# A change to a kernel

A Trainium2 kernel in raw Bass. Each change is traced through the code before it is run; then its result is given, and at the end why.

## The inputs

From the reference program:

~~~python
D_MODEL = 1024
BATCH = 1
SEQ = 1024
DEPTH = 1
GRID_W = 64
D_MIX = D_MODEL
D_ATTN = D_MIX // 2
D_FOUR = D_MIX - D_ATTN
N_HEADS_A = 8
HEAD_DIM = D_ATTN // N_HEADS_A
WIN_H = 8
WIN_W = 16
N_FOUR_GROUPS = 8
FOUR_GROUP_DIM = D_FOUR // N_FOUR_GROUPS
D_PROJ = 3 * D_ATTN + D_FOUR
N_EXPERT_GROUPS = 4
EXPERTS_PER_GROUP = 8
N_EXPERTS = N_EXPERT_GROUPS * EXPERTS_PER_GROUP
TOP_K_FINE = 2
D_EXPERT = D_MODEL // 4
RMS_EPS = 1e-6
kernel_name = "hymba_natten_fnet_hiermoe_encoder"
_drawn_inputs = setup_inputs
def setup_inputs(seed: int = 0) -> dict:
    key = jax.random.key(seed)
    ks = jax.random.split(key, 18)
    f32 = jnp.float32
    nrm = lambda k, shape, s: jax.random.normal(k, shape, f32) * s
    gain = lambda k, shape: 1.0 + 0.05 * jax.random.normal(k, shape, f32)
    return {
        "x": jax.random.normal(ks[0], (BATCH, SEQ, D_MODEL), f32),
        "norm_mix": gain(ks[1], (DEPTH, D_MODEL)),
        "w_in": nrm(ks[2], (DEPTH, D_MODEL, D_PROJ), D_MODEL ** -0.5),
        "rpb": nrm(ks[3], (DEPTH, N_HEADS_A, 2 * WIN_H - 1, 2 * WIN_W - 1), 0.5),
        "w_four": nrm(ks[4], (DEPTH, N_FOUR_GROUPS, FOUR_GROUP_DIM, FOUR_GROUP_DIM), FOUR_GROUP_DIM ** -0.5),
        "b_four": nrm(ks[5], (DEPTH, D_FOUR), 0.02),
        "g_attn_out": gain(ks[6], (DEPTH, D_ATTN)),
        "g_four_out": gain(ks[7], (DEPTH, D_FOUR)),
        "w_out": nrm(ks[8], (DEPTH, D_MIX, D_MODEL), D_MIX ** -0.5),
        "norm_moe": gain(ks[9], (DEPTH, D_MODEL)),
        "w_router_coarse": nrm(ks[10], (DEPTH, D_MODEL, N_EXPERT_GROUPS), D_MODEL ** -0.5),
        "b_router_coarse": nrm(ks[11], (DEPTH, N_EXPERT_GROUPS), 0.01),
        "w_router_fine": nrm(ks[12], (DEPTH, D_MODEL, N_EXPERTS), D_MODEL ** -0.5),
        "b_router_fine": nrm(ks[13], (DEPTH, N_EXPERTS), 0.01),
        "w_gate": nrm(ks[14], (DEPTH, N_EXPERTS, D_MODEL, D_EXPERT), D_MODEL ** -0.5),
        "w_up": nrm(ks[15], (DEPTH, N_EXPERTS, D_MODEL, D_EXPERT), D_MODEL ** -0.5),
        "w_down": nrm(ks[16], (DEPTH, N_EXPERTS, D_EXPERT, D_MODEL), D_EXPERT ** -0.5),
        "norm_final": gain(ks[17], (D_MODEL,)),
    }
def setup_inputs(seed=0):
    import zlib
    import numpy as np
    out = dict(_drawn_inputs(seed))
    spreads = {}
    factors = {'b_router_coarse': 13.188, 'b_router_fine': 4.128}
    for name, (base, spread) in spreads.items():
        noise = np.random.default_rng([zlib.crc32(name.encode()), seed]).standard_normal(out[name].shape)
        drawn = base * np.exp(spread * noise) if base else spread * noise
        out[name] = __import__('jax').numpy.asarray(drawn.astype(out[name].dtype))
    for name, factor in factors.items():
        out[name] = (out[name] * factor).astype(out[name].dtype)
    return out
~~~

## The kernel

This version passes the check below. Parts that the changes do not touch are left out, as marked.

~~~python
import concourse.bass as bass
import concourse.mybir as mybir
import numpy as np
from contextlib import ExitStack
P = 128
T, D = 1024, 1024
NT, KD = T // P, D // P
GRID_W, ROWS = 64, 16
HEADS, DH = 8, 64
WIN_H, WIN_W = 8, 16
DM = 512
NC = DM // P
QR, QC = 8, 16
KR, KC = 12, 32
NK = KR * KC
COL_BASE = (0, 8, 24, 32)
RPB_R, RPB_C = 2 * WIN_H - 1, 2 * WIN_W - 1
FG = 8
HALF = T // 2
NG, NF = 4, 32
EPG = NF // NG
FE = 256
CAP = P
BLOCKS = T // CAP
SLOTS = BLOCKS * NF * CAP
RING = 3
USES = [(NF - r + RING - 1) // RING for r in range(RING)]
SKIP = 1 << 20
EPS = 1e-6
BIG = 1e30
RPB_PAD = 160
RPB_N = HEADS * RPB_R * RPB_C
Z0 = (RPB_R // 2 - 4) * RPB_C - 1
G_LEN = (HEADS - 1) * RPB_R * RPB_C + (KR - 1 + RPB_R // 2) * RPB_C + (KC - 1) + RPB_C // 2 - Z0 + 1
C_ID, C_TRI, C_CC, C_SC = 0, 128, 256, 384
C_IOTA, C_IOTAM, C_GRP, C_SLOT, C_IOTA4, C_ALT = 512, 544, 576, 608, 640, 644
C_N = 648
S_SLOT, S_ROW, S_TILE = 0, P, P + 1
S_N = P + 1 + 2 * NT
# ... lines 40 to 77 left out
def build(nc, io, out):
    f32, f32r, bf16 = mybir.dt.float32, mybir.dt.float32r, mybir.dt.bfloat16
    i32, u32 = mybir.dt.int32, mybir.dt.uint32
    ALU, ACT, AX = mybir.AluOpType, mybir.ActivationFunctionType, mybir.AxisListType
    v_dram = nc.dram_tensor("v_rows", (T, DM), f32).ap()
    rpb_dram = nc.dram_tensor("rpb_padded", (1, RPB_N + 2 * RPB_PAD), f32)
    hn_dram = nc.dram_tensor("hn_rows", (T, D), f32).ap()
    slot_dram = nc.dram_tensor("slot_table", (SLOTS, 2), u32).ap()
    y_dram = nc.dram_tensor("y_rows", (2 * T, D), f32).ap()
# ... lines 87 to 96 left out
    BASE = 16512
    def at(name, kb, shape, dtype=f32):
        return nc.alloc_sbuf_tensor_at(name, shape, dtype, offset=BASE + int(kb * 32) * 32)
    def sem(name):
        return ctx.enter_context(nc.semaphore(name))
    with ctx:
        small = at("small", 0, [P, C_N])
        ident = small[:, C_ID:C_ID + P]
# ... lines 105 to 137 left out
        yT = at("yT", 52, [P, NC, T])
# ... lines 139 to 150 left out
        oT = at("oT", 148, [P, NC, T])
# ... lines 152 to 155 left out
        mT_hi = at("mT_hi", 68, [P, KD, T], f32r)
        mT_lo = at("mT_lo", 100, [P, KD, T], f32r)
        h = at("h", 36, [P, NT, D])
        x_res = at("x_res", 132, [P, 4, 512])
        hn = at("hn", 140, [P, 2, D])
        junk_h = at("junk_h", 148, [P, D])
        g_moe = at("g_moe", 152, [P, D])
        w_r = at("w_r", 156, [P, KD, NG + NF])
        b_r = at("b_r", 207.6, [P, NG + NF])
        fill = at("fill", 158, [P, 512], u32)
        hT = at("hT", 165, [P, 2, KD, P])
        lg = at("lg", 191, [P, NT, NG + NF])
        c_d = at("c_d", 192.2, [P, NT, NG])
        c_e = at("c_e", 192.4, [P, NT, NG])
        c_eq = at("c_eq", 192.6, [P, NT, NG])
        c_cand = at("c_cand", 192.8, [P, NT, NG])
        r8 = at("r8", 193, [P, 12, NT])
        f_m = at("f_m", 176, [P, NT, NF])
        f_eq = at("f_eq", 177, [P, NT, NF])
        f_cand = at("f_cand", 178, [P, NT, NF])
        oh1 = at("oh1", 197, [P, NT, NF])
# ... lines 177 to 215 left out
        bank = [ctx.enter_context(nc.psum_tensor(f"bank{i}", [P, 512], f32)) for i in range(8)]
# ... lines 217 to 220 left out
        HALVES, ONES, WBD_ZERO, ZEROS, ODD_ZERO, TRI = 1, 2, 3, 4, 5, 7
# ... lines 222 to 229 left out
        bm_set, s_done, s_shift, p_set, p_tr, pT_act, pT_dve, pv_done = (
            sem(n) for n in ("bm_set", "s_done", "s_shift", "p_set", "p_tr", "pT_act", "pT_dve", "pv_done"))
        o_inv, o_normed, o_sq, o_rs, o_scaled, o_tr, oT_set = (
            sem(n) for n in ("o_inv", "o_normed", "o_sq", "o_rs", "o_scaled", "o_tr", "oT_set"))
        wo_loaded = [sem(f"wo_loaded{i}") for i in range(3)]
        wo_gained, wo_hi_set, wo_lo_set, m_hi_set, m_lo_set, wo_done, h_part, h_set = (
            sem(n) for n in ("wo_gained", "wo_hi_set", "wo_lo_set", "m_hi_set", "m_lo_set", "wo_done", "h_part", "h_set"))
        xr_loaded = [sem(f"xr_loaded{i}") for i in range(4)]
        gmoe_in, router_in, filled = (sem(n) for n in ("gmoe_in", "router_in", "filled"))
        h_sq, h_rs, hn_set, h_tr, hT_set, r_done = (sem(n) for n in ("h_sq", "h_rs", "hn_set", "h_tr", "hT_set", "r_done"))
        hn_stored = [sem(f"hn_stored{i}") for i in range(2)]
        rt, c_sub, c_exp, d_sub, d_exp, oh_set, rank_done, slots_set, vals_set, slots_scattered = (
            sem(n) for n in ("rt", "c_sub", "c_exp", "d_sub", "d_exp", "oh_set", "rank_done", "slots_set", "vals_set", "slots_scattered"))
        slots_loaded, xg_zero, most_set, gu_half, amid_done, amid_set = (
            sem(n) for n in ("slots_loaded", "xg_zero", "most_set", "gu_half", "amid_done", "amid_set"))
        f_ssum, hT_set_act = (sem(n) for n in ("f_ssum", "hT_set_act"))
        slotc_in, sel_set, in_slot_set, table_done, table_set = (
            sem(n) for n in ("slotc_in", "sel_set", "in_slot_set", "table_done", "table_set"))
        gu_loaded = [sem(f"gu_loaded{i}") for i in range(RING)]
# ... lines 249 to 260 left out
        CHUNKS = [("u", 3 * DM), ("u", 3 * DM + 256), ("q", 0), ("q", 256), ("k", DM), ("k", DM + 256),
                  ("v", 2 * DM), ("v", 2 * DM + 256)]
        GROUPS = []
# ... lines 264 to 270 left out
        CHUNK_END = [sum(x[0] <= w for x in GROUPS) for w in range(len(CHUNKS))]
        BY_ACT = [g for g, (_, kind, _, half) in enumerate(GROUPS) if kind in "qk" or (kind == "u" and half == 1)]
        BY_DVE = [g for g in range(len(GROUPS)) if g not in BY_ACT]
        def u_group(c, half):
            return GROUPS.index((c // 2, "u", c % 2, half))
        def x_bank(t, j):
            return bank[4 + 2 * (t % 2) + j]
        def wait_evacuated(eng, g):
            if g in BY_ACT:
                eng.wait_ge(evac_act, BY_ACT.index(g) + 1)
            else:
                eng.wait_ge(evac_dve, BY_DVE.index(g) + 1)
        QT = [(a, b) for a in range(2) for b in range(4)]
        M = len(QT) * HEADS
        def wait_pT(eng, m):
            eng.wait_ge(pT_dve if m % 2 else pT_act, m // 2 + 1)
        def three(pe, dst, hi, lo, rhi, rlo, first, last):
            pe.matmul(dst, hi, rhi, start=first, stop=False)
            pe.matmul(dst, hi, rlo, start=False, stop=False)
            return pe.matmul(dst, lo, rhi, start=False, stop=last)
        def chunk_c(w):
            return CHUNKS[w][1]
        def slot(p, k, d):
            return (p + d) % 2, k + (p + d) // 2
        def ge(eng, which, value):
            if not isinstance(value, int) or value > 0:
                eng.wait_ge(which, value)
        def ring_at(l, b):
            return l % RING, USES[l % RING] * b + l // RING
        def expert_pass(eng, step, b):
            def peeled(l):
                step(l, l, NF * b + l, NF // 2 * b + l // 2, l % 2, lambda d: ring_at(l + d, b))
# ... lines 303 to 306 left out
                    def ring(d):
                        place, uses = ring_at(4 + u + d, b)
                        return place, uses + 2 * i
# ... lines 310 to 312 left out
        def all_blocks(eng, step, before=None):
            expert_pass(eng, step, 0)
            eng.wait_ge(most_set, 1)
            over = eng.value_load(most_i[0:1, 0:1])
            with eng.If(over > CAP):
                if before:
                    before()
                with eng.Fori(1, BLOCKS) as b:
                    expert_pass(eng, step, b)
            with eng.Else():
                eng.nop()
            eng.nop()
        @block.sync
        def _(sp):
            sp.dma_start(small[:], io["c_small"]).then_inc(consts_in, 16)
            sp.dma_start(slot_c[:], io["c_slots"]).then_inc(slotc_in, 16)
            for t in range(NT):
# ... lines 330 to 333 left out
                if t == 0:
                    for k, name in ((0, "norm_mix"), (8, "g_attn_out"), (12, "g_four_out"), (16, "b_four")):
                        src = io[name].rearrange("o (k p) -> (o k) p", p=P)
                        sp.dma_start(rows20[k:k + src.shape[0], :], src).then_inc(consts_in, 16)
            sp.wait_ge(init_set, WBD_ZERO)
            for g in range(FG):
# ... lines 340 to 362 left out
            for g in range(4):
                for j in range(4):
                    for lo_b, hi_b in ((0, 3), (1, 2)):
# ... lines 366 to 368 left out
                        dst = vk[32 * j:32 * j + 32, 4 * g + lo_b:4 * g + hi_b + 1:hi_b - lo_b, :]
                        sp.dma_start(dst, src).then_inc(vk_in, 16)
            sp.wait_ge(rpb_mid, 48)
            for i in range(QR):
                src = bass.AP(rpb_dram, RPB_PAD + Z0 - RPB_C * i - (QC - 1), [[1, QC], [1, G_LEN]])
                sp.dma_start(bias_g[QC * i:QC * i + QC, :], src).then_inc(bias_in, 16)
            sp.dma_start(mask[:].rearrange("p a b -> p (a b)"), io["c_mask"]).then_inc(bias_in, 16)
            sp.wait_ge(f_rs, 1)
            def load_wo(i):
                n, c = i // KD, i % KD
                if i >= 3:
                    sp.wait_ge(wo_lo_set, i - 2)
                sp.dma_start(wo_raw[:, i % 3, :], w_out[:, c, 512 * n:512 * n + 512]).then_inc(wo_loaded[i % 3], 16)
            def load_xr(i):
                n, t = i // NT, i % NT
                if i >= 4:
                    sp.wait_ge(h_part, i - 3)
                sp.dma_start(x_res[:, i % 4, :], x_rows[:, t, 512 * n:512 * n + 512]).then_inc(xr_loaded[i % 4], 16)
# ... lines 387 to 394 left out
            sp.dma_start(g_moe[:], io["norm_moe"].partition_broadcast(P).rearrange("p o n -> p (o n)")).then_inc(gmoe_in, 16)
            sp.dma_start(w_r[:, :, 0:NG], io["w_router_coarse"].rearrange("o (k p) n -> p (o k) n", p=P)).then_inc(router_in, 16)
            sp.dma_start(w_r[:, :, NG:], io["w_router_fine"].rearrange("o (k p) n -> p (o k) n", p=P)).then_inc(router_in, 16)
            sp.dma_start(b_r[:, 0:NG], io["b_router_coarse"].partition_broadcast(P).rearrange("p o n -> p (o n)")).then_inc(router_in, 16)
            sp.dma_start(b_r[:, NG:], io["b_router_fine"].partition_broadcast(P).rearrange("p o n -> p (o n)")).then_inc(router_in, 16)
            def store_hn(t):
                sp.wait_ge(hn_set, t + 1)
                sp.dma_start(hn_rows[:, t, :], hn[:, t % 2, :]).then_inc(hn_stored[t % 2], 16)
# ... lines 403 to 412 left out
            def one(ap, e):
                return ap[:, bass.ds(e, 1), :, :].rearrange("p o k n -> p (o k) n")
            def load_expert(e, r, split, gathers=0):
                if split is not None:
                    sp.wait_ge(gu_hi_set, 2 * split)
                    sp.wait_ge(gu_lo_set, 2 * split)
                sp.dma_start(gu_raw[r][:, :, 0, :], one(w_gate, e)).then_inc(gu_loaded[r], 16)
                sp.dma_start(gu_raw[r][:, :, 1, :], one(w_up, e)).then_inc(gu_loaded[r], 16)
                if split is not None:
                    sp.wait_ge(dn_hi_set, split)
                    sp.wait_ge(dn_lo_set, split)
                if gathers:
                    sp.wait_ge(idxx_set, gathers)
                sp.dma_start(dn_raw[r][:], one(w_down, e)).then_inc(dn_loaded[r], 16)
            def load_rest(b):
                with sp.Fori(1, NF // RING) as i:
                    for r in range(RING):
                        load_expert(RING * i + r, r, NF * b + RING * i + r - RING + 1)
                for l in range(NF // RING * RING, NF):
                    load_expert(l, l % RING, NF * b + l - RING + 1)
            load_expert(0, 0, None)
            load_expert(1, 1, None)
            sp.wait_ge(r_done, NT)
            sp.wait_ge(filled, 16)
            load_expert(2, 2, None, gathers=2)
# ... lines 438 to 468 left out
        def _(act):
            def split_w_hi(w):
                act.wait_ge(w_gained, w + 1)
                if w >= 2:
                    act.wait_ge(proj_done, CHUNK_END[w - 2])
                act.activation(w_hi[:, w % 2, :, :], w_raw[:, w % 2, :, :], ACT.Copy).then_inc(w_hi_set, 1)
            def x_square(t):
                act.wait_ge(x_loaded[t], 16)
                if t:
                    act.wait_ge(x_sq, t)
                act.activation(junk_x[:],
                               x_in[:, t, :], ACT.Square, accum_out=ss_x[:, t:t + 1]).then_inc(x_sq, 1)
# ... lines 481 to 483 left out
            for t in range(NT):
                if t + 2 < NT:
                    x_square(t + 2)
                for j in range(2):
                    act.wait_ge(x_tr, 2 * t + j + 1)
                    act.activation(xT_hi[:, 4 * j:4 * j + 4, t * P:(t + 1) * P], x_bank(t, j)[:, :].rearrange("p (k n) -> p k n", n=P),
                                   ACT.Copy).then_inc(x_hi, 1)
                if t == 3:
                    split_w_hi(0)
            split_w_hi(1)
            for g, (w, kind, s, half) in enumerate(GROUPS):
                if g in BY_ACT:
# ... lines 496 to 498 left out
                    if kind == "u":
                        if c >= 2:
                            wait_evacuated(act, u_group(c - 2, 0))
                        act.activation(u_top[:, c % 2, :], src, ACT.Copy).then_inc(evac_act, 1)
                    elif kind == "q":
                        dst = qT[:, c, 512 * half:512 * half + 512].rearrange("p (b i w) -> p i b w", b=4, i=QR)[:, :, :, ::-1]
                        act.activation(dst, src.rearrange("p (i b w) -> p i b w", i=QR, b=4), ACT.Copy, scale=-DH ** -0.5).then_inc(evac_act, 1)
                    else:
                        act.activation(kT[:, c, 512 * half:512 * half + 512], src, ACT.Copy).then_inc(evac_act, 1)
                last_of_chunk = g + 1 == len(GROUPS) or GROUPS[g + 1][0] != w
                if last_of_chunk and w + 2 < len(CHUNKS):
                    split_w_hi(w + 2)
                if g == 8:
                    act.wait_ge(m_done, 2)
                    for i in range(2):
                        act.activation(m_chan[:, i, :, :].rearrange("p c n -> p (c n)"), bank[6 + i][:, :], ACT.Copy).then_inc(m_set, 1)
            for i in range(4):
                act.wait_ge(f1_done, i + 1)
                act.activation(a_even[:, i, :], bank[4 + i][:, :], ACT.Copy).then_inc(f1_act, 1)
            act.wait_ge(amid_done, 1)
            act.activation(a_mid[:], bank[0][0:1, :], ACT.Copy).then_inc(amid_set, 1)
            def y_square(c):
                act.wait_ge(f2_dve, c + 1)
                act.activation(y_sq[:, c, :], yT[:, c, :], ACT.Square).then_inc(y_squared, 1)
            for c in range(NC):
                act.wait_ge(f2_done, 2 * c + 1)
# ... lines 525 to 531 left out
            def o_square(q):
                act.wait_ge(o_normed, q + 1)
                if q:
                    act.wait_ge(o_scaled, q)
                act.activation(junk_o[:], o_sb[:, q % 2, :], ACT.Square, accum_out=ss_o[:, q:q + 1]).then_inc(o_sq, 1)
            def o_scale(q):
                act.wait_ge(o_rs, q + 1)
                act.wait_ge(o_sq, q + 1)
                act.activation(o_sb[:, q % 2, :], o_sb[:, q % 2, :], ACT.Copy, scale=ss_o[:, q:q + 1]).then_inc(o_scaled, 1)
            def o_place(q):
                a, b = QT[q]
                act.wait_ge(o_tr, q + 1)
                dst = oT[:].rearrange("p c (r w) -> p c r w", w=GRID_W)[:, :, QR * a:QR * a + QR, QC * b:QC * b + QC]
                act.activation(dst, bank[7][:, :].rearrange("p (c r w) -> p c r w", c=NC, w=QC)[:, :, :, ::-1], ACT.Copy).then_inc(oT_set, 1)
            def split_wo_hi(i):
                n, c = i // KD, i % KD
                act.wait_ge(wo_gained, i + 1)
                act.activation(wo_hi[n][:, c, :], wo_raw[:, i % 3, :], ACT.Copy).then_inc(wo_hi_set, 1)
            def pT_copy(m):
                act.wait_ge(p_tr, m + 1)
                if m >= 2:
                    act.wait_ge(pv_done, m - 1)
                act.activation(pT[:, m % 2, :], bank[3 + m % 2][:, 0:NK], ACT.Copy).then_inc(pT_act, 1)
            for m in range(M):
                q, hd = m // HEADS, m % HEADS
# ... lines 557 to 567 left out
                if q:
                    if hd == 3:
                        o_square(q - 1)
                    if hd == 4:
                        o_scale(q - 1)
                    if hd == 7:
                        o_place(q - 1)
                if m >= 14 and m % 6 == 2 and (m - 14) // 6 < KD:
                    split_wo_hi((m - 14) // 6)
            o_square(7)
            o_scale(7)
            o_place(7)
            for t in range(NT):
                for j, src in ((0, oT), (1, yT)):
                    act.wait_ge(oT_set, 8)
                    act.activation(mT_hi[:, 4 * j:4 * j + 4, t * P:(t + 1) * P], src[:, :, t * P:(t + 1) * P], ACT.Copy).then_inc(m_hi_set, 1)
            for i in range(KD, 2 * KD):
                split_wo_hi(i)
            for t in range(NT + 1):
                if t < NT:
                    act.wait_ge(h_set, NT + t + 1)
                    act.activation(junk_h[:], h[:, t, :], ACT.Square, accum_out=ss_h[:, t:t + 1]).then_inc(h_sq, 1)
                if t >= 1:
                    u = t - 1
                    act.wait_ge(h_tr, 2 * u + 1)
                    if u >= 2:
                        act.wait_ge(r_done, u - 1)
                    act.activation(hT[:, u % 2, 0:4, :].rearrange("p k n -> p (k n)"), bank[4][:, :], ACT.Copy).then_inc(hT_set_act, 1)
            def gu_hi_half(r, j):
                act.activation(gu_hi[:, 4 * j:4 * j + 4, :], gu_raw[r][:, 4 * j:4 * j + 4, :, :].rearrange("p k a n -> p k (a n)"),
                               ACT.Copy).then_inc(gu_hi_set, 1)
            def dn_high(n1, p1, r, uses):
                act.wait_ge(dn_loaded[r], 16 * (uses + 1))
                ge(act, dn_done, n1 - 1)
                act.activation(dn_hi[:, p1, :, :], dn_raw[r][:], ACT.Copy).then_inc(dn_hi_set, 1)
            def first_splits(n1, r, uses):
                act.wait_ge(gu_loaded[r], 32 * (uses + 1))
                ge(act, gu_done, n1)
                gu_hi_half(r, 0)
                gu_hi_half(r, 1)
                dn_high(n1, 0, r, uses)
            def xgT_high(n1):
                act.wait_ge(xg_tr, n1 + 1)
                act.wait_ge(gu_done, n1) if not isinstance(n1, int) or n1 > 0 else None
                act.activation(xgT_hi[:, 0:4, :].rearrange("p k n -> p (k n)"), bank[2][:, :], ACT.Copy).then_inc(xgT_hi_set, 1)
                act.activation(xgT_hi[:, 4:8, :].rearrange("p k n -> p (k n)"), bank[3][:, :], ACT.Copy).then_inc(xgT_hi_set, 1)
            def step(l, e, n, k, p, ring):
                if l == 0:
# ... lines 616 to 625 left out
                if l != 0:
                    act.wait_ge(hid_tr, n)
                    act.activation(hidT_hi[:].rearrange("p k n -> p (k n)"), bank[4][:, 0:2 * P], ACT.Copy).then_inc(hidT_hi_set, 1)
                if l is None or l < NF - 1:
                    r, uses = ring(1)
# ... lines 631 to 648 left out
        def _(dve):
            def split_w_lo(w):
                dve.wait_ge(w_hi_set, w + 1)
                dve.tensor_tensor(w_lo[:, w % 2, :, :], w_raw[:, w % 2, :, :], w_hi[:, w % 2, :, :].bitcast(f32), ALU.subtract)\
                   .then_inc(w_lo_set, 1)
# ... lines 654 to 677 left out
            for g, (w, kind, s, half) in enumerate(GROUPS):
                if g in BY_DVE:
                    dve.wait_ge(proj_done, g + 1)
                    src = bank[g % 4][:, :]
                    if kind == "u":
# ... lines 683 to 688 left out
                        dve.tensor_tensor(u_even[:, c, 1:HALF], src[:, 1:HALF], rev, ALU.add)
                        dve.tensor_tensor(u_odd[:, c, 1:HALF], src[:, 1:HALF], rev, ALU.subtract).then_inc(evac_dve, 1)
                    else:
                        i = g - 24
                        if i >= 4:
                            dve.wait_ge(v_stored[i % 4], 16 * (i // 4))
                        dve.tensor_copy(v_out[:, i % 4, :], src[:, 0:256]).then_inc(evac_dve, 1)
                last_of_chunk = g + 1 == len(GROUPS) or GROUPS[g + 1][0] != w
                if last_of_chunk and w + 2 < len(CHUNKS):
# ... lines 698 to 701 left out
            dve.wait_ge(f_mid, 1)
            dve.tensor_tensor(yT[:, :, HALF:HALF + 1].rearrange("p c o -> p (c o)"), bank[4][:, 0:NC], b_four, ALU.add).then_inc(f_mid_set, 1)
            def sum_squares(c):
                dve.wait_ge(y_squared, c + 1)
                ge(dve, y_summed, c - 1)
                dve.tensor_tensor(y_sq[:, 0, :], y_sq[:, 0, :], y_sq[:, c, :], ALU.add).then_inc(y_summed, 1)
            for c in range(NC):
# ... lines 709 to 713 left out
                dve.tensor_tensor(yT[:, c, 0:HALF], y_tmp[:, c % 2, :], yo[:, :], ALU.subtract)
                dve.tensor_tensor(yT[:, c, T - 1:HALF:-1], y_tmp[:, c % 2, 1:HALF], yo[:, 1:HALF], ALU.add).then_inc(f2_dve, 1)
            def score(m):
                dve.wait_ge(s_done, m + 1)
                dve.wait_ge(bm_set, m + 1)
                if m >= 2:
                    dve.wait_ge(p_set, m - 1)
                dve.tensor_tensor_reduce(out=s_sb[:, m % 2, :], in0=bank[m % 3][:, 0:NK], in1=bm[:, m % 3, :], scale=1.0, scalar=3e38,
                                         op0=ALU.add, op1=ALU.min, accum_out=s_min[:, m % 4:m % 4 + 1]).then_inc(s_shift, 1)
            def pT_copy(m):
                dve.wait_ge(p_tr, m + 1)
                if m >= 2:
                    dve.wait_ge(pv_done, m - 1)
                dve.tensor_copy(pT[:, m % 2, :], bank[3 + m % 2][:, 0:NK]).then_inc(pT_dve, 1)
            def o_norm(q):
                dve.wait_ge(p_set, 8 * (q + 1))
                dve.reciprocal(r_inv[:, q % 2, :], r_sum[:, q % 2, :]).then_inc(o_inv, 1)
                dve.wait_ge(o_inv, q + 1)
                dve.wait_ge(pv_done, 8 * (q + 1))
                if q >= 2:
                    dve.wait_ge(o_tr, q - 1)
                dve.tensor_tensor(o_sb[:, q % 2, :].rearrange("p (h d) -> p h d", d=DH), bank[5 + q % 2][:, :].rearrange("p (h d) -> p h d", d=DH),
                                  r_inv[:, q % 2, :].unsqueeze(2).broadcast_to([P, HEADS, DH]), ALU.mult).then_inc(o_normed, 1)
            def split_wo_lo(i):
                n, c = i // KD, i % KD
                dve.wait_ge(wo_hi_set, i + 1)
                dve.tensor_tensor(wo_lo[n][:, c, :], wo_raw[:, i % 3, :], wo_hi[n][:, c, :].bitcast(f32), ALU.subtract).then_inc(wo_lo_set, 1)
# ... lines 741 to 745 left out
                if m == 2:
                    sum_squares(NC - 1)
                if m == 4:
                    dve.wait_ge(f_ssum, 1)
                    dve.tensor_copy(ss_f[:], bank[7][:, 0:NT]).then_inc(f_moved, 1)
                if m >= 8 and m % 8 == 2 and m // 8 - 1 < 7:
                    o_norm(m // 8 - 1)
                if m >= 16 and m % 6 == 4 and (m - 16) // 6 < KD:
                    split_wo_lo((m - 16) // 6)
            o_norm(7)
            def m_low(t):
                for j, src in ((0, oT), (1, yT)):
                    dve.wait_ge(m_hi_set, 2 * t + j + 1)
                    part = (slice(None), slice(4 * j, 4 * j + 4), slice(t * P, (t + 1) * P))
                    last = dve.tensor_tensor(mT_lo[part], src[:, :, t * P:(t + 1) * P], mT_hi[part].bitcast(f32), ALU.subtract)
                last.then_inc(m_lo_set, 1)
            def h_rows(i):
                n, t = i // NT, i % NT
                part = h[:, t, 512 * n:512 * n + 512]
                dve.wait_ge(wo_done, 2 * i + 2)
                dve.wait_ge(xr_loaded[i % 4], 16 * (i // 4 + 1))
                dve.scalar_tensor_tensor(part, bank[2 * (i % 2) + 1][:, :], ss_f[:, t:t + 1], x_res[:, i % 4, :], ALU.mult, ALU.add).then_inc(h_part, 1)
                dve.wait_ge(h_part, i + 1)
                dve.tensor_tensor(part, bank[2 * (i % 2)][:, :], part, ALU.add).then_inc(h_set, 1)
            for t in range(4):
                m_low(t)
            dve.wait_ge(f_rs, 1)
            h_rows(0)
            m_low(4)
            m_low(5)
            h_rows(1)
            m_low(6)
            m_low(7)
            for i in range(2, NT):
# ... lines 780 to 785 left out
            for t in range(NT + 1):
                if t < NT:
                    h_rows(NT + t)
                    dve.wait_ge(h_rs, t + 1)
                    if t >= 2:
                        dve.wait_ge(hn_stored[t % 2], 16 * (t // 2))
                        dve.wait_ge(h_tr, 2 * (t - 1))
                    dve.scalar_tensor_tensor(hn[:, t % 2, :], h[:, t, :], ss_h[:, t:t + 1], g_moe[:], ALU.mult, ALU.mult).then_inc(hn_set, 1)
                if t:
                    u = t - 1
                    dve.wait_ge(h_tr, 2 * u + 2)
                    if u >= 2:
                        dve.wait_ge(r_done, u - 1)
                    dve.tensor_copy(hT[:, u % 2, 4:8, :].rearrange("p k n -> p (k n)"), bank[5][:, :]).then_inc(hT_set, 1)
            dve.memset(xg[:].rearrange("p a n -> p (a n)"), 0.0).then_inc(xg_zero, 1)
            links = [0]
            def link(instruction):
                links[0] += 1
                instruction.then_inc(rt, 1)
                dve.wait_ge(rt, links[0])
            def over_tiles(ap, n):
                return ap.unsqueeze(1).broadcast_to([P, NT, n])
            def over_last(ap, n):
                return ap.unsqueeze(2).broadcast_to([P, NT, n])
            iota, iotam, grp = (small[:, c:c + NF] for c in (C_IOTA, C_IOTAM, C_GRP))
            c_max, gi, m1, e1, m2, dm, ex, gsum, den, den_r, tmp, e2 = (r8[:, i, :] for i in range(12))
            dve.wait_ge(r_done, NT)
            dve.wait_ge(router_in, 64)
            link(dve.tensor_tensor(lg[:], bank[6][:, 0:NT * (NG + NF)].rearrange("p (t n) -> p t n", n=NG + NF),
                                   over_tiles(b_r[:], NG + NF), ALU.add))
            link(dve.tensor_reduce(c_max, lg[:, :, 0:NG], AX.X, ALU.max))
            dve.tensor_tensor(c_d[:], lg[:, :, 0:NG], over_last(c_max, NG), ALU.subtract).then_inc(c_sub, 1)
            dve.wait_ge(c_sub, 1)
            link(dve.tensor_scalar(c_eq[:], c_d[:], 0.0, None, ALU.is_equal))
            link(dve.scalar_tensor_tensor(c_cand[:], c_eq[:], -100.0, over_tiles(small[:, C_IOTA4:C_IOTA4 + NG], NG), ALU.mult, ALU.add))
            link(dve.tensor_reduce(gi, c_cand[:], AX.X, ALU.min))
            link(dve.tensor_tensor(f_eq[:], over_tiles(grp, NF), over_last(gi, NF), ALU.is_equal))
            link(dve.tensor_scalar(f_eq[:], f_eq[:], -1.0, BIG, ALU.add, ALU.mult))
            link(dve.tensor_tensor(f_m[:], lg[:, :, NG:], f_eq[:], ALU.add))
            def best(value, index, one_hot):
                link(dve.tensor_reduce(value, f_m[:], AX.X, ALU.max))
                link(dve.tensor_tensor(f_eq[:], f_m[:], over_last(value, NF), ALU.is_equal))
                link(dve.scalar_tensor_tensor(f_cand[:], f_eq[:], -100.0, over_tiles(iota, NF), ALU.mult, ALU.add))
                link(dve.tensor_reduce(index, f_cand[:], AX.X, ALU.min))
                link(dve.tensor_tensor(one_hot, over_tiles(iotam, NF), over_last(index, NF), ALU.is_equal))
# ... lines 831 to 862 left out
            def place_all():
                link(dve.tensor_copy(rank_i[:], ranks))
                link(dve.tensor_single_scalar(rank_i[:], rank_i[:], 7, ALU.arith_shift_right))
                link(dve.tensor_copy(rank_b[:], rank_i[:]))
                link(dve.scalar_tensor_tensor(rank[:], rank_b[:], float(NF * CAP - CAP), ranks, ALU.mult, ALU.add))
                link(dve.tensor_tensor(rank[:], rank[:], over_tiles(small[:, C_SLOT:C_SLOT + NF], NF), ALU.add))
                dve.tensor_tensor(pick[:, 0, :, :], rank[:], oh1[:], ALU.mult)
                link(dve.tensor_tensor(pick[:, 1, :, :], rank[:], oh2[:], ALU.mult))
                link(dve.tensor_reduce(slot_f[:].rearrange("p c t -> p (c t)"), pick[:].rearrange("p c t n -> p (c t) n"), AX.X, ALU.add))
                dve.tensor_copy(slot_of[:], slot_f[:]).then_inc(slots_set, 1)
            def gu_lo_half(r, j, n1):
                dve.wait_ge(gu_hi_set, 2 * n1 + j + 1)
                dve.tensor_tensor(gu_lo[:, 4 * j:4 * j + 4, :], gu_raw[r][:, 4 * j:4 * j + 4, :, :].rearrange("p k a n -> p k (a n)"),
                                  gu_hi[:, 4 * j:4 * j + 4, :].bitcast(f32), ALU.subtract).then_inc(gu_lo_set, 1)
            def xgT_low(n1):
                for j in range(2):
                    dve.wait_ge(xgT_hi_set, 2 * n1 + j + 1)
                    dve.tensor_tensor(xgT_lo[:, 4 * j:4 * j + 4, :].rearrange("p k n -> p (k n)"), bank[2 + j][:, :],
                                      xgT_hi[:, 4 * j:4 * j + 4, :].rearrange("p k n -> p (k n)").bitcast(f32), ALU.subtract).then_inc(xgT_lo_set, 1)
            def y_rows_out(n2, p2, k2):
                dve.wait_ge(dn_done, n2 + 1)
                ge(dve, y_out[p2], 16 * k2)
                dve.tensor_copy(y_sb[:, p2, 0:512], bank[5][:, :])
                dve.tensor_copy(y_sb[:, p2, 512:], bank[6][:, :]).then_inc(y_set, 1)
# ... lines 887 to 931 left out
            def rms(ss, ready, value, done, n):
                pool.wait_ge(ready, value)
                pool.tensor_scalar(ss, ss, 1.0 / n, EPS, ALU.mult, ALU.add).then_inc(rms_mid, 1)
                rms_count[0] += 1
                pool.wait_ge(rms_mid, rms_count[0])
                e = half_neg[:, 0:1] if ss.shape[1] == 1 else half_neg[:, 0:1].broadcast_to(list(ss.shape))
                pool.tensor_tensor(ss, ss, e, ALU.pow).then_inc(done, 1)
            def gain_w(w):
                pool.wait_ge(w_loaded[w % 2], 16 * (w // 2 + 1))
                pool.tensor_tensor(w_raw[:, w % 2, :, :], w_raw[:, w % 2, :, :], g_mix.unsqueeze(2).broadcast_to([P, KD, 256]), ALU.mult)\
                    .then_inc(w_gained, 1)
            def gain_first(j):
                pool.wait_ge(w_loaded[0], 16)
                rows = slice(4 * j, 4 * j + 4)
                last = pool.tensor_tensor(w_raw[:, 0, rows, :], w_raw[:, 0, rows, :], g_mix[:, rows].unsqueeze(2).broadcast_to([P, 4, 256]), ALU.mult)
                if j == 1:
                    last.then_inc(w_gained, 1)
# ... lines 949 to 957 left out
            def gain_wo(i):
                n, c = i // KD, i % KD
                pool.wait_ge(wo_loaded[i % 3], 16 * (i // 3 + 1))
                pool.tensor_scalar(wo_raw[:, i % 3, :], wo_raw[:, i % 3, :], g_merged[:, c:c + 1], None, ALU.mult).then_inc(wo_gained, 1)
# ... lines 962 to 996 left out
            def scatter_slots():
                pool.wait_ge(filled, 16)
                pool.wait_ge(slots_set, 1)
                pool.wait_ge(vals_set, 3)
                for t in range(NT):
                    for c in range(2):
                        pool.indirect_dma_start(slot_dram, bass.IndirectOffsetOnAxis(ap=slot_of[:, c, t:t + 1], axis=0), slot_val[:, t, c, :], None)\
                            .then_inc(slots_scattered, 16)
            def gather(e2, n2, p2, k2):
                pool.tensor_tensor(idx_x[:, p2, :], slot_all[:, e2, 0:1], zero_i[:], ALU.add).then_inc(idxx_set, 1)
                pool.wait_ge(idxx_set, n2 + 1)
                pool.sem_inc(idx_seen, 1)
                pool.indirect_dma_start(xg[:, p2, :], None, hn_dram, bass.IndirectOffsetOnAxis(ap=idx_x[:, p2, :], axis=0),
                                        bounds_check=T - 1, oob_is_err=False).then_inc(xg_in[p2], 16)
            def scatter(e2, n2, p2, k2):
                pool.wait_ge(y_set, n2 + 1)
                ge(pool, y_out[p2], 16 * k2)
                pool.tensor_tensor(idx_y[:, p2, :], slot_all[:, e2, 1:2], zero_i[:], ALU.add).then_inc(idxy_set, 1)
                pool.wait_ge(idxy_set, n2 + 1)
                pool.sem_inc(idx_seen, 1)
                pool.indirect_dma_start(y_dram, bass.IndirectOffsetOnAxis(ap=idx_y[:, p2, :], axis=0), y_sb[:, p2, :], None,
                                        bounds_check=2 * T - 1, oob_is_err=False).then_inc(y_out[p2], 16)
            def dn_low(n1, p1, r):
                pool.wait_ge(dn_hi_set, n1 + 1)
                pool.tensor_tensor(dn_lo[:, p1, :, :], dn_raw[r][:], dn_hi[:, p1, :, :].bitcast(f32), ALU.subtract).then_inc(dn_lo_set, 1)
# ... lines 1022 to 1050 left out
        def _(pe):
            pe.wait_ge(consts_in, 80)
            pe.transpose(bank[7][:, 0:20], rows20[:], ident[0:20, 0:20]).then_inc(cols_tr, 1)
            def x_T(t):
                pe.wait_ge(x_scaled, t + 1)
                for j in range(2):
                    if t >= 2:
                        pe.wait_ge(x_lo, 2 * (t - 2) + j + 1)
                    for k in range(4):
                        d = 4 * j + k
                        last = pe.transpose(x_bank(t, j)[:, k * P:(k + 1) * P], x_in[:, t, d * P:(d + 1) * P], ident)
                    last.then_inc(x_tr, 1)
# ... lines 1063 to 1132 left out
            def scores(m):
                q, hd = m // HEADS, m % HEADS
                a, b = QT[q]
                rows = slice(DH * (hd % 2), DH * (hd % 2) + DH)
                if m >= 3:
                    pe.wait_ge(s_shift, m - 2)
                grid_k = kT[rows, hd // 2, :].rearrange("p (r w) -> p r w", w=GRID_W)
                pe.matmul(bank[m % 3][:, 0:NK].rearrange("p (r w) -> p r w", w=KC), qT[rows, hd // 2, q * P:(q + 1) * P],
                          grid_k[:, 4 * a:4 * a + KR, COL_BASE[b]:COL_BASE[b] + KC], start=True, stop=True).then_inc(s_done, 1)
            def probs_T(m):
                pe.wait_ge(p_set, m + 1)
                if m >= 2:
                    wait_pT(pe, m - 2)
                for j in range(3):
                    last = pe.transpose(bank[3 + m % 2][:, j * P:(j + 1) * P], p_sb[:, m % 2, j * P:(j + 1) * P], ident)
                last.then_inc(p_tr, 1)
            def values(m):
# ... lines 1150 to 1160 left out
                last.then_inc(pv_done, 1)
            def o_T(q):
                pe.wait_ge(o_scaled, q + 1)
                if q:
                    pe.wait_ge(oT_set, q)
                for c in range(NC):
                    last = pe.transpose(bank[7][:, c * P:(c + 1) * P], o_sb[:, q % 2, c * P:(c + 1) * P], ident)
                last.then_inc(o_tr, 1)
# ... lines 1169 to 1176 left out
                    values(m - 1)
                if m == 3:
                    pe.wait_ge(y_summed, NC - 1)
                    pe.wait_ge(init_set, ONES)
                    for t in range(NT):
                        last = pe.matmul(bank[7][:, t:t + 1], y_sq[:, 0, t * P:(t + 1) * P], ones_col[:], start=True, stop=True)
                    last.then_inc(f_ssum, 1)
                if m >= 8 and m % 8 == 7 and m < M:
                    o_T(m // 8 - 1)
            o_T(7)
            for i in range(2 * NT):
                n, t = i // NT, i % NT
                tok = slice(t * P, (t + 1) * P)
                if n == 0:
                    pe.wait_ge(m_lo_set, t + 1)
                if i >= 2:
                    pe.wait_ge(h_set, i - 1)
                for part in range(2):
                    for k in range(4):
                        c = 4 * part + k
                        if t == 0:
                            pe.wait_ge(wo_lo_set, KD * n + c + 1)
                        last = three(pe, bank[2 * (i % 2) + part][:, :], mT_hi[:, c, tok], mT_lo[:, c, tok],
                                     wo_hi[n][:, c, :], wo_lo[n][:, c, :], k == 0, k == 3)
                    last.then_inc(wo_done, 1)
                def hn_T(u):
                    pe.wait_ge(hn_set, u + 1)
                    for j in range(2):
                        if u and j == 0:
                            pe.wait_ge(hT_set_act, u)
                        if u and j == 1:
                            pe.wait_ge(hT_set, u)
                        for k in range(4):
                            d = 4 * j + k
                            last = pe.transpose(bank[4 + j][:, k * P:(k + 1) * P], hn[:, u % 2, d * P:(d + 1) * P], ident)
                        last.then_inc(h_tr, 1)
                def route(u):
                    pe.wait_ge(hT_set_act, u + 1)
                    pe.wait_ge(hT_set, u + 1)
                    pe.wait_ge(router_in, 64)
                    for k in range(KD):
                        last = pe.matmul(bank[6][:, u * (NG + NF):(u + 1) * (NG + NF)], hT[:, u % 2, k, :], w_r[:, k, :],
                                         start=(k == 0), stop=(k == KD - 1))
                    last.then_inc(r_done, 1)
                if n == 1 and t >= 1:
                    hn_T(t - 1)
                if n == 1 and t >= 2:
                    route(t - 2)
            route(NT - 2)
            hn_T(NT - 1)
            route(NT - 1)
            pe.wait_ge(oh_set, 1)
            pe.wait_ge(init_set, TRI)
            for t in range(NT + 1):
                dst = bank[7][:, t * NF:(t + 1) * NF]
                for u in range(min(t + 1, NT)):
                    last = pe.matmul(dst, tri_ones[:, 0 if u == t else 1, :], oh[:, u, :], start=(u == 0), stop=(u == min(t, NT - 1)))
            last.then_inc(rank_done, 1)
            pe.wait_ge(sel_set, 4)
            for c in range(2):
                pe.wait_ge(in_slot_set, c + 1)
# ... lines 1238 to 1241 left out
            def x_T(n1, p1, k1):
                pe.wait_ge(xg_in[p1], 16 * (k1 + 1))
                ge(pe, xgT_lo_set, 2 * n1)
                for d in range(KD):
                    last = pe.transpose(bank[2 + d // 4][:, d % 4 * P:(d % 4 + 1) * P], xg[:, p1, d * P:(d + 1) * P], ident)
                last.then_inc(xg_tr, 1)
            def gate_up(n, p, j):
                pe.wait_ge(gu_lo_set, 2 * n + j + 1)
                for k in range(4):
                    d = 4 * j + k
                    last = three(pe, bank[p][:, :], xgT_hi[:, d, :], xgT_lo[:, d, :], gu_hi[:, d, :], gu_lo[:, d, :], d == 0, d == KD - 1)
                last.then_inc(gu_done if j else gu_half, 1)
            def step(l, e, n, k, p, ring):
                if l == 0:
# ... lines 1256 to 1284 left out
_INPUTS = ("x", "norm_mix", "w_in", "rpb", "w_four", "b_four", "g_attn_out", "g_four_out", "w_out", "norm_moe",
           "w_router_coarse", "b_router_coarse", "w_router_fine", "b_router_fine", "w_gate", "w_up", "w_down", "norm_final")
def kernel(**inputs):
    import concourse.bacc as bacc
    from concourse.bass_utils import run_bass_kernel_spmd
    nc = bacc.Bacc("TRN2", target_bir_lowering=False, num_devices=1)
    arrays = {name: np.ascontiguousarray(inputs[name]) for name in _INPUTS}
    arrays.update(constants())
    io = {name: nc.dram_tensor(name, a.shape, mybir.dt.float32, kind="ExternalInput").ap() for name, a in arrays.items()}
    out = nc.dram_tensor("out", (1, T, D), mybir.dt.float32, kind="ExternalOutput").ap()
    build(nc, io, out)
    result = run_bass_kernel_spmd(nc, [arrays], core_ids=[0])
    return result.results[0]["out"]
~~~

## The check

Each version is built for the chip and then run in the instruction-level simulator with its race detector on. The run must end, and the outputs must be finite and agree with the reference within bounds. A version can fail by a data race, a semaphore race, a deadlock, NaN or inf, wrong values, a read of memory that it has not written, or a refusal by the build. The simulator fills memory that was never written with NaN and refuses most reads of bytes that still belong to an earlier tile.

## Change 1, to the kernel above

~~~diff
--- before.py
+++ after.py
@@ -164,6 +164,7 @@
         b_r = at("b_r", 207.6, [P, NG + NF])
         fill = at("fill", 158, [P, 512], u32)
         hT = at("hT", 165, [P, 2, KD, P])
+        lgT = at("lgT", 197, [NG + NF, NT, P])
         lg = at("lg", 191, [P, NT, NG + NF])
         c_d = at("c_d", 192.2, [P, NT, NG])
         c_e = at("c_e", 192.4, [P, NT, NG])
@@ -236,6 +237,7 @@
             sem(n) for n in ("wo_gained", "wo_hi_set", "wo_lo_set", "m_hi_set", "m_lo_set", "wo_done", "h_part", "h_set"))
         xr_loaded = [sem(f"xr_loaded{i}") for i in range(4)]
         gmoe_in, router_in, filled = (sem(n) for n in ("gmoe_in", "router_in", "filled"))
+        r_mul, lgT_set = sem("r_mul"), sem("lgT_set")
         h_sq, h_rs, hn_set, h_tr, hT_set, r_done = (sem(n) for n in ("h_sq", "h_rs", "hn_set", "h_tr", "hT_set", "r_done"))
         hn_stored = [sem(f"hn_stored{i}") for i in range(2)]
         rt, c_sub, c_exp, d_sub, d_exp, oh_set, rank_done, slots_set, vals_set, slots_scattered = (
@@ -574,16 +576,29 @@
                         o_place(q - 1)
                 if m >= 14 and m % 6 == 2 and (m - 14) // 6 < KD:
                     split_wo_hi((m - 14) // 6)
+            def split_m_hi(t):
+                act.wait_ge(s_done, M)
+                for j, src in ((0, oT), (1, yT)):
+                    act.wait_ge(oT_set, 4 if t < NT // 2 else 8)
+                    act.activation(mT_hi[:, 4 * j:4 * j + 4, t * P:(t + 1) * P], src[:, :, t * P:(t + 1) * P], ACT.Copy).then_inc(m_hi_set, 1)
+            split_m_hi(0)
             o_square(7)
+            split_m_hi(1)
             o_scale(7)
+            split_m_hi(2)
             o_place(7)
-            for t in range(NT):
-                for j, src in ((0, oT), (1, yT)):
-                    act.wait_ge(oT_set, 8)
-                    act.activation(mT_hi[:, 4 * j:4 * j + 4, t * P:(t + 1) * P], src[:, :, t * P:(t + 1) * P], ACT.Copy).then_inc(m_hi_set, 1)
+            for t in range(3, NT):
+                split_m_hi(t)
             for i in range(KD, 2 * KD):
                 split_wo_hi(i)
+            def lgT_copy(u):
+                act.wait_ge(r_mul, u + 1)
+                act.activation(lgT[:, u, :], bank[6][0:NG + NF, 0:P], ACT.Copy).then_inc(lgT_set, 1)
             for t in range(NT + 1):
+                if t >= 3:
+                    lgT_copy(t - 3)
+                if t == NT:
+                    lgT_copy(t - 2)
                 if t < NT:
                     act.wait_ge(h_set, NT + t + 1)
                     act.activation(junk_h[:], h[:, t, :], ACT.Square, accum_out=ss_h[:, t:t + 1]).then_inc(h_sq, 1)
@@ -591,8 +606,9 @@
                     u = t - 1
                     act.wait_ge(h_tr, 2 * u + 1)
                     if u >= 2:
-                        act.wait_ge(r_done, u - 1)
+                        act.wait_ge(r_mul, u - 1)
                     act.activation(hT[:, u % 2, 0:4, :].rearrange("p k n -> p (k n)"), bank[4][:, :], ACT.Copy).then_inc(hT_set_act, 1)
+            lgT_copy(NT - 1)
             def gu_hi_half(r, j):
                 act.activation(gu_hi[:, 4 * j:4 * j + 4, :], gu_raw[r][:, 4 * j:4 * j + 4, :, :].rearrange("p k a n -> p k (a n)"),
                                ACT.Copy).then_inc(gu_hi_set, 1)
@@ -752,7 +768,6 @@
                     o_norm(m // 8 - 1)
                 if m >= 16 and m % 6 == 4 and (m - 16) // 6 < KD:
                     split_wo_lo((m - 16) // 6)
-            o_norm(7)
             def m_low(t):
                 for j, src in ((0, oT), (1, yT)):
                     dve.wait_ge(m_hi_set, 2 * t + j + 1)
@@ -767,7 +782,9 @@
                 dve.scalar_tensor_tensor(part, bank[2 * (i % 2) + 1][:, :], ss_f[:, t:t + 1], x_res[:, i % 4, :], ALU.mult, ALU.add).then_inc(h_part, 1)
                 dve.wait_ge(h_part, i + 1)
                 dve.tensor_tensor(part, bank[2 * (i % 2)][:, :], part, ALU.add).then_inc(h_set, 1)
-            for t in range(4):
+            m_low(0)
+            o_norm(7)
+            for t in range(1, 4):
                 m_low(t)
             dve.wait_ge(f_rs, 1)
             h_rows(0)
@@ -795,7 +812,7 @@
                     u = t - 1
                     dve.wait_ge(h_tr, 2 * u + 2)
                     if u >= 2:
-                        dve.wait_ge(r_done, u - 1)
+                        dve.wait_ge(r_mul, u - 1)
                     dve.tensor_copy(hT[:, u % 2, 4:8, :].rearrange("p k n -> p (k n)"), bank[5][:, :]).then_inc(hT_set, 1)
             dve.memset(xg[:].rearrange("p a n -> p (a n)"), 0.0).then_inc(xg_zero, 1)
             links = [0]
@@ -811,7 +828,7 @@
             c_max, gi, m1, e1, m2, dm, ex, gsum, den, den_r, tmp, e2 = (r8[:, i, :] for i in range(12))
             dve.wait_ge(r_done, NT)
             dve.wait_ge(router_in, 64)
-            link(dve.tensor_tensor(lg[:], bank[6][:, 0:NT * (NG + NF)].rearrange("p (t n) -> p t n", n=NG + NF),
+            link(dve.tensor_tensor(lg[:], bank[7][:, 0:NT * (NG + NF)].rearrange("p (t n) -> p t n", n=NG + NF),
                                    over_tiles(b_r[:], NG + NF), ALU.add))
             link(dve.tensor_reduce(c_max, lg[:, :, 0:NG], AX.X, ALU.max))
             dve.tensor_tensor(c_d[:], lg[:, :, 0:NG], over_last(c_max, NG), ALU.subtract).then_inc(c_sub, 1)
@@ -1183,7 +1200,6 @@
                     last.then_inc(f_ssum, 1)
                 if m >= 8 and m % 8 == 7 and m < M:
                     o_T(m // 8 - 1)
-            o_T(7)
             for i in range(2 * NT):
                 n, t = i // NT, i % NT
                 tok = slice(t * P, (t + 1) * P)
@@ -1199,6 +1215,8 @@
                         last = three(pe, bank[2 * (i % 2) + part][:, :], mT_hi[:, c, tok], mT_lo[:, c, tok],
                                      wo_hi[n][:, c, :], wo_lo[n][:, c, :], k == 0, k == 3)
                     last.then_inc(wo_done, 1)
+                if i == 0:
+                    o_T(7)
                 def hn_T(u):
                     pe.wait_ge(hn_set, u + 1)
                     for j in range(2):
@@ -1214,17 +1232,28 @@
                     pe.wait_ge(hT_set_act, u + 1)
                     pe.wait_ge(hT_set, u + 1)
                     pe.wait_ge(router_in, 64)
+                    if u:
+                        pe.wait_ge(lgT_set, u)
                     for k in range(KD):
-                        last = pe.matmul(bank[6][:, u * (NG + NF):(u + 1) * (NG + NF)], hT[:, u % 2, k, :], w_r[:, k, :],
+                        last = pe.matmul(bank[6][0:NG + NF, 0:P], w_r[:, k, :], hT[:, u % 2, k, :],
                                          start=(k == 0), stop=(k == KD - 1))
-                    last.then_inc(r_done, 1)
+                    last.then_inc(r_mul, 1)
+                def logits_T(u):
+                    pe.wait_ge(lgT_set, u + 1)
+                    pe.transpose(bank[7][:, u * (NG + NF):(u + 1) * (NG + NF)], lgT[:, u, :], ident[0:NG + NF, 0:NG + NF]).then_inc(r_done, 1)
                 if n == 1 and t >= 1:
                     hn_T(t - 1)
                 if n == 1 and t >= 2:
                     route(t - 2)
+                if n == 1 and t >= 4:
+                    logits_T(t - 4)
             route(NT - 2)
             hn_T(NT - 1)
+            logits_T(4)
+            logits_T(5)
             route(NT - 1)
+            logits_T(6)
+            logits_T(7)
             pe.wait_ge(oh_set, 1)
             pe.wait_ge(init_set, TRI)
             for t in range(NT + 1):
~~~

### Trace

1. Hunks, in order.
- New SBUF tensor `lgT` at kb 197, shape [36, 8, 128] f32; `oh1` is also at 197.
- New semaphores `r_mul`, `lgT_set`.
- ACT: `split_m_hi(t)` waits `s_done` ≥ 64 and `oT_set` ≥ 4 (t<4) or 8; t=0,1,2 are interleaved with `o_square(7)`, `o_scale(7)`, `o_place(7)`. New `lgT_copy(u)` reads `bank[6][0:36, 0:128]`.
- ACT: the `hT` reuse wait moves from `r_done` to `r_mul`; final `lgT_copy(7)`.
- DVE: `o_norm(7)` moves behind `m_low(0)`.
- DVE: the `hT` reuse wait moves to `r_mul`; `lg` reads `bank[7]`.
- PE: `o_T(7)` moves behind the i=0 output projection.
- PE: `route` swaps operands and increments `r_mul`; new `logits_T` writes `bank[7]` and increments `r_done`.

2. Do tiles t<4 of `oT` exist at `oT_set` ≥ 4? Token = r·64+w, and `QT[0..3]` has a=0, rows 0–7, tokens 0–511, which are t=0..3. `o_place(4..7)` writes tokens 512–1023, disjoint bytes. `act.wait_ge(oT_set, 4 ...)` covers the reads; t≥4 still waits for 8.

3. Does the early write of `mT_hi` hit a live tensor? `mT_hi` spans kb 68–100, `mT_lo` kb 100–132. Before the change the first write followed `oT_set` ≥ 8, which implies, through `o_T(7)`, `o_scale(7)`, `o_square(7)` and `o_norm(7)`, `p_set` ≥ 64 and `pv_done` ≥ 64. Now `split_m_hi(0)` waits only on `s_done` ≥ 64, which closes PE's reads of `qT` and `kT`. ACT has issued all its own loop work before it. Not covered by a wait: `values(63)` (`pT` and whatever else it reads), `pT_copy(63)`. `m_low(0)` waits only on `m_hi_set` 1 and 2, so kb 100–132 has the same exposure. The addresses of the attention tensors are left out (lines 105–155 in part), as is the body of `values`; no printed tensor of that phase lies in kb 68–132 (`yT` 52–68, `oT` 148–164). The question stays open on unseen lines.

4. Cycle at the end of attention? ACT: `split_m_hi(0)` needs `s_done` 64, from `scores(63)`, which waits `s_shift` ≥ 61, issued in the DVE loop. DVE: `m_low(0)` needs `m_hi_set` 2, then `o_norm(7)` needs `p_set` 64 and `pv_done` 64; `pT_copy(63)` is odd, so DVE's, and the passing order puts it ahead of `o_norm(7)` in the loop. ACT `o_square(7)` needs `o_normed` 8. PE i=0 needs `m_lo_set` 1 and `wo_lo_set` up to 8 (`split_wo_lo(7)` at m=58, `split_wo_hi(7)` at m=56), then `o_T(7)` needs `o_scaled` 8. ACT gives that after `split_m_hi(1)`, which blocks on nothing new. `o_place(7)` needs `o_tr` 8; PE supplies it before i=1. DVE `m_low(3)` needs `m_hi_set` 8, from `split_m_hi(3)` after `o_place(7)`. Every wait has an earlier producer.

5. Banks at i=0, now ahead of `o_T(7)`: banks 0 and 1. Their last readers are `score(63)` (63%3=0) and `score(61)`. `m_lo_set` 1 comes from a later DVE instruction, and `pv_done` 64's matmuls precede on PE after `probs_T(63)` waited `p_set` ≥ 64, which follows the scores' results. i=1 uses banks 2, 3: `score(62)` and `pT_copy(62)`; `values(62)` precedes and `o_T(7)` waited `o_scaled` 8. `o_T(7)` keeps `pe.wait_ge(oT_set, 7)` for bank 7. `m_low` reads of `oT` follow `m_hi_set`.

6. Router counts. PE order: `route(0..5)` at t=2..7, `logits_T(0..3)` at t=4..7, then `route(6)`, `hn_T(7)`, `logits_T(4)`, `(5)`, `route(7)`, `logits_T(6)`, `(7)`. ACT: `lgT_copy(0..4)` at t=3..7, at t=8 `lgT_copy(5)` and `(6)`, then `(7)`: eight copies in order. `r_mul`, `lgT_set`, `r_done` each reach 8, each from one engine.

7. Cycle in the router? ACT trip t issues `lgT_copy(t-3)`, the square of t, the `hT` copy of t−1. `route(u)` needs `hT_set_act` u+1 (ACT trip u+1) and `lgT_set` u (ACT trip u+2, first instruction, needing only `r_mul` u). For u=1: PE t=3; ACT trip 3 starts with `lgT_copy(0)`, needing `route(0)` from PE t=2. Before `route(1)`, PE runs `hn_T(2)`, needing `hn_set` 3 from DVE, which follows ACT's square in trip 2. Met. `logits_T(0)` at t=4 needs `lgT_set` 1, already passed. Tail: `route(6)` needs `hT_set_act` 7 (trip 7, `h_tr` 13 from `hn_T(6)`), `hT_set` 7 (DVE trip 7, `r_mul` ≥ 5) and `lgT_set` 6 (trip 8, `r_mul` 6 from `route(5)`). ACT's `lgT_copy(6)` needs `r_mul` 7 from `route(6)`, which PE issues before `hn_T(7)`. ACT then copies `hT` 7 at `h_tr` 15, `route(7)` runs, `lgT_copy(7)` follows. No deadlock.

8. Bank 6. Write by `route(u)`, read by `lgT_copy(u)` after `r_mul` u+1, overwrite after `pe.wait_ge(lgT_set, u)`. First write follows `o_norm(7)`'s read of bank 6 through `o_T(7)`. `start=(k == 0)` opens each group. Later writers of bank 6 stand after `logits_T(7)`, which waits `lgT_set` 8. `hT` slot u%2 is read by `route(u-2)`, complete at `r_mul` u−1: the count matches.

9. Bank 7. `logits_T(0)` at i=12 follows `o_place(7)`: `m_lo_set` 5 at i=4 needs `m_hi_set` 10, behind `oT_set` 8. Columns 0–287 fit 512. DVE reads after `r_done` ≥ 8, all 128 partitions written. The rank matmuls rewrite bank 7 after `pe.wait_ge(oh_set, 1)`; `oh_set`'s increment is left out (lines 831–862), but those lines follow the `link` chain that starts with the `lg` read, whose `dve.wait_ge(rt, ...)` precedes them.

10. Operands. Matmul: stationary `w_r[:, k, :]` [128, 36], moving [128, 128], output [36, 128] at partition 0, both f32. Transpose: input [36, 128], identity [36, 36], output [128, 36], f32, so the pairing rule for 1- and 2-byte transposes on the Trainium skill's page "PSUM — Partial Sum Buffer" does not apply. out[n, token] transposed gives [token, n], the layout `lg` expects; the bias is still added there.

11. `lgT` space: 8·128·4 = 4096 bytes, kb 197–201, offset 16512+201728 = 218240 to 222336, under 229376. `oh1` (197–198) is written in `best`, after `dve.wait_ge(r_done, NT)`, hence after every read of `lgT`. Every `lgT[:, u, :]` is written before `lgT_set` u+1. Other tensors at kb 198–201 are in left-out lines 177–215, and earlier tenants in 105–155; whether one is filled by a DMA or an early instruction during the router phase (`slot_c`, `tri_ones`, `wo_hi`, `gu_raw`) is not shown. `sp.wait_ge(r_done, NT)` now also implies `r_mul` 8, so `load_expert(2)` stays behind all `hT` and `lgT` reads.

12. Weighing. The printed lines show no unordered pair, no cycle and no count mismatch. The riskiest new access is the early write of `mT_hi` and `mT_lo` over attention-phase storage, closed for the score operands by `act.wait_ge(s_done, M)` and open for `values` operands whose addresses are unseen; second is `lgT` over kb 198–201. Either could show as a data race. On the printed lines the forecast is a pass.

Verdict before the run: it passes the check (chance of passing: 62 in 100).

### Result

The version passed the check.

## Why change 1 passed

A near version failed with a data race:

~~~text
PsumBankConflict: PSUM bank conflict (core 0): Activation READ(bank6) and the earlier PE WRITE(bank6) both use PSUM bank 6, partitions 0-31, and nothing orders them: the earlier instruction is PE instruction #1935 and engine Activation is only synchronized with PE instructions through #1923.
Prior Instruction I-7117 :  PE Matmult out=[dt.float32@bank6_set+128:[[512, 36], [1, 128]]] in=[dt.float32@hT_112_set+1920:[[2048, 128], [1, 128]], dt.float32@w_r_109_set+252:[[288, 128], [1, 36]]] start_tensor_calc=False stop_tensor_calc=True tile_size=(128, 64) tile_position=(0, 0)  update:S[r_mul]++1
[cut]
~~~

From that version to this one:

~~~diff
--- before.py
+++ after.py
@@ -594,6 +594,10 @@
             def lgT_copy(u):
                 act.wait_ge(r_mul, u + 1)
-                act.activation(lgT[:, u, :], bank[6][0:NG + NF, (u % 4) * P:(u % 4 + 1) * P], ACT.Copy).then_inc(lgT_set, 1)
+                act.activation(lgT[:, u, :], bank[6][0:NG + NF, 0:P], ACT.Copy).then_inc(lgT_set, 1)
             for t in range(NT + 1):
+                if t >= 3:
+                    lgT_copy(t - 3)
+                if t == NT:
+                    lgT_copy(t - 2)
                 if t < NT:
                     act.wait_ge(h_set, NT + t + 1)
@@ -605,8 +609,5 @@
                         act.wait_ge(r_mul, u - 1)
                     act.activation(hT[:, u % 2, 0:4, :].rearrange("p k n -> p (k n)"), bank[4][:, :], ACT.Copy).then_inc(hT_set_act, 1)
-                if t >= 3:
-                    lgT_copy(t - 3)
-            lgT_copy(6)
-            lgT_copy(7)
+            lgT_copy(NT - 1)
             def gu_hi_half(r, j):
                 act.activation(gu_hi[:, 4 * j:4 * j + 4, :], gu_raw[r][:, 4 * j:4 * j + 4, :, :].rearrange("p k a n -> p k (a n)"),
@@ -1232,8 +1233,8 @@
                     pe.wait_ge(hT_set, u + 1)
                     pe.wait_ge(router_in, 64)
-                    if u >= 4:
-                        pe.wait_ge(lgT_set, u - 3)
+                    if u:
+                        pe.wait_ge(lgT_set, u)
                     for k in range(KD):
-                        last = pe.matmul(bank[6][0:NG + NF, (u % 4) * P:(u % 4 + 1) * P], w_r[:, k, :], hT[:, u % 2, k, :],
+                        last = pe.matmul(bank[6][0:NG + NF, 0:P], w_r[:, k, :], hT[:, u % 2, k, :],
                                          start=(k == 0), stop=(k == KD - 1))
                     last.then_inc(r_mul, 1)
~~~

The weakest place is bank 6, where `route` writes while ACT's `lgT_copy` reads. Two waits make them alternate: `act.wait_ge(r_mul, u + 1)` before each copy, and `pe.wait_ge(lgT_set, u)` before the next group.

The near version rotated columns, `(u % 4) * P`, and waited only `if u >= 4` for `lgT_set, u - 3`. The message names a matmul at `bank6_set+128`, `hT` +1920 (slot 1, k=7) and `w_r` +252 (k=7): the last of `route(1)` or `route(5)`. The gap from #1923 to #1935 is 12, which fits four `hn_T` transposes plus eight matmuls after ACT's `h_tr` wait. The pair is likely `lgT_copy(0)` against `route(1)`, which waited on no `lgT_set`.

The columns were disjoint. The deciding rule is in the message and on the Trainium skill's page "PSUM — Partial Sum Buffer": two engines must be kept apart per bank and 32-partition quadrant whatever the address, and on trn2 a collision raises an error and corrupts reads.

The tighter wait needs `lgT_copy(5)` ahead of the `hT` copy in ACT's trip 8. Left at the end, `lgT_copy(5)` would follow the wait for `h_tr` 15 from `hn_T(7)`, which PE issues after `route(6)`, a cycle (not run). The simulator pass settles nothing about the chip.

The trace in hindsight. The forecast was right. Step 8 decided it with `pe.wait_ge(lgT_set, u)`, though without stating the bank-and-quadrant rule, and step 12 ranked other accesses as riskier than bank 6.

Step 7's "`lgT_set` u (ACT trip u+2, first instruction" is false for u=7: `lgT_copy(6)` is the second instruction of trip 8. Step 3's "waits only on `s_done` ≥ 64" is false as worded: `split_m_hi(0)` also waits for `oT_set` ≥ 4.

Steps 3 and 11 rested on left-out addresses, steps 4 and 5 on the left-out attention loops, step 7 on the left-out producer of `h_rs`, step 9 on the unseen `oh_set` increment. The pass settles, for the simulator only, the doubts over the early `mT_hi` and `mT_lo` writes and over `lgT` at kb 198–201.

To carry over. When a change makes ACT or DVE read a PSUM bank that PE keeps writing in a loop, check that each read and the next matmul group are ordered both ways per bank and quadrant, since separate columns do not separate them. After tightening such a wait, run the last trips by hand for a cycle.
